# A change to a kernel

A Trainium2 kernel in raw Bass. Each change is traced through the code before it is run; then its result is given, and at the end why.

## The inputs

From the reference program:

~~~python
D_MODEL = 1024
BATCH = 1
SEQ = 512
DEPTH = 1
HEAD_DIM = 64
ROPE_THETA = 10000.0
EPS = 1e-6
NEG_INF = -1e30
DSW_WINDOWS = (128, 512, 2048)
DSW_DILATIONS = (1, 4, 16)
DSW_GROUPS = 3
DSW_HEADS_PER_GROUP = D_MODEL // 128
DSW_HEADS = DSW_GROUPS * DSW_HEADS_PER_GROUP
DSW_QKV_WIDTH = DSW_HEADS * HEAD_DIM
DSW_OUT_WIDTH = DSW_HEADS_PER_GROUP * HEAD_DIM
DIFF_HEADS = D_MODEL // (2 * HEAD_DIM)
DIFF_QK_WIDTH = DIFF_HEADS * 2 * HEAD_DIM
DIFF_V_WIDTH = DIFF_HEADS * 2 * HEAD_DIM
Q_BLOCK = 128
IN_WIDTHS = (DSW_QKV_WIDTH, DSW_QKV_WIDTH, DSW_QKV_WIDTH, DSW_OUT_WIDTH,
             DIFF_QK_WIDTH, DIFF_QK_WIDTH, DIFF_V_WIDTH, DIFF_V_WIDTH,
             2 * D_MODEL)
IN_WIDTH = sum(IN_WIDTHS)
kernel_name = "hybrid_dilated_diff_attention_block"
_drawn_inputs = setup_inputs
def setup_inputs(seed: int = 0) -> dict:
    key = jax.random.key(seed)
    ks = jax.random.split(key, 20)
    D = D_MODEL
    nrm = jax.random.normal
    x = nrm(ks[0], (BATCH, SEQ, D), jnp.float32)
    c = nrm(ks[1], (BATCH, D), jnp.float32)
    positions = (jnp.arange(SEQ, dtype=jnp.int32)[None, :]
                 + jax.random.randint(ks[2], (BATCH, 1), 0, 1024, dtype=jnp.int32))
    w_ada = nrm(ks[3], (DEPTH, D, 3 * D), jnp.float32) * (0.5 * D ** -0.5)
    b_ada = nrm(ks[4], (DEPTH, 3 * D), jnp.float32) * 0.02
    norm_pre = 1.0 + 0.01 * nrm(ks[5], (DEPTH, D), jnp.float32)
    w_in = nrm(ks[6], (DEPTH, D, IN_WIDTH), jnp.float32) * D ** -0.5
    lambda_q1 = nrm(ks[7], (DEPTH, HEAD_DIM), jnp.float32) * 0.1
    lambda_k1 = nrm(ks[8], (DEPTH, HEAD_DIM), jnp.float32) * 0.1
    lambda_q2 = nrm(ks[9], (DEPTH, HEAD_DIM), jnp.float32) * 0.1
    lambda_k2 = nrm(ks[10], (DEPTH, HEAD_DIM), jnp.float32) * 0.1
    diff_subln = 1.0 + 0.01 * nrm(ks[11], (DEPTH, 2 * HEAD_DIM), jnp.float32)
    w_proj_a = nrm(ks[12], (DEPTH, DSW_OUT_WIDTH, D), jnp.float32) * DSW_OUT_WIDTH ** -0.5
    w_proj_b = nrm(ks[13], (DEPTH, DIFF_V_WIDTH, D), jnp.float32) * DIFF_V_WIDTH ** -0.5
    w_out = nrm(ks[14], (DEPTH, D, D), jnp.float32) * D ** -0.5
    norm_post = 1.0 + 0.01 * nrm(ks[15], (DEPTH, D), jnp.float32)
    return {"x": x, "c": c, "positions": positions, "w_ada": w_ada, "b_ada": b_ada,
            "norm_pre": norm_pre, "w_in": w_in, "lambda_q1": lambda_q1, "lambda_k1": lambda_k1,
            "lambda_q2": lambda_q2, "lambda_k2": lambda_k2, "diff_subln": diff_subln,
            "w_proj_a": w_proj_a, "w_proj_b": w_proj_b, "w_out": w_out, "norm_post": norm_post}
def setup_inputs(seed=0):
    import zlib
    import numpy as np
    out = dict(_drawn_inputs(seed))
    spreads = {}
    factors = {'norm_pre': 8.0,
     'lambda_q1': 63.904,
     'lambda_k1': 64.0,
     'lambda_q2': 32.01,
     'lambda_k2': 49.104,
     'diff_subln': 64.0,
     'norm_post': 47.441}
    for name, (base, spread) in spreads.items():
        noise = np.random.default_rng([zlib.crc32(name.encode()), seed]).standard_normal(out[name].shape)
        drawn = base * np.exp(spread * noise) if base else spread * noise
        out[name] = __import__('jax').numpy.asarray(drawn.astype(out[name].dtype))
    for name, factor in factors.items():
        out[name] = (out[name] * factor).astype(out[name].dtype)
    return out
~~~

## The kernel

This version passes the check below. Parts that the changes do not touch are left out, as marked.

~~~python
from contextlib import ExitStack
import numpy as np
import concourse.bass as bass
from concourse import mybir
from concourse.alu_op_type import AluOpType as ALU
ACT = mybir.ActivationFunctionType
F32 = mybir.dt.float32
F32R = mybir.dt.float32r
BF16 = mybir.dt.bfloat16
I32 = mybir.dt.int32
AX_X = mybir.AxisListType.X
P = 128
D = 1024
S = 512
KT = D // P
NT = S // P
HD = 64
BW = 256
EPS = 1e-6
SCALE = HD ** -0.5
# ... lines 21 to 30 left out
N_WIN, N_DIFF = 6, 4
# ... lines 32 to 36 left out
        self.kind, self.which, self.weights, self.col, self.nk = kind, which, weights, col, nk
# ... lines 38 to 40 left out
        self.kind, self.which = block.kind, block.which
# ... lines 42 to 51 left out
def plan():
# ... lines 53 to 73 left out
    tiles, start_tick, tick = [], [], 0
# ... lines 75 to 82 left out
    tiles[1], tiles[2] = tiles[2], tiles[1]
    tiles[1].u, tiles[2].u = 1, 2
# ... lines 85 to 106 left out
    return blocks, tiles, start_tick, end, t0, steps
def build(nc, x, c, positions, w_ada, b_ada, norm_pre, w_in, lambda_q1, lambda_k1, lambda_q2,
          lambda_k2, diff_subln, w_proj_a, w_proj_b, w_out, norm_post, rope_rows, out):
    blocks, tiles, start_tick, END, T0, steps = plan()
    NB = len(blocks)
    def by_tick(items, at):
        found = {}
        for i in items:
            found.setdefault(at(i), []).append(i)
        return lambda t: found.get(t, [])
    tiles_done = by_tick(tiles, lambda t: t.last)
# ... lines 118 to 131 left out
    vt_at = by_tick([t for t in tiles if t.kind == "vt"], lambda t: free_turn(t.last + (1 if t.j else 2)))
# ... lines 133 to 148 left out
    prep_at = lambda t: prep.get(t, [])
# ... lines 150 to 163 left out
    for t in range(LAST_TICK + 1):
# ... lines 165 to 169 left out
            turned_no["ya", tt] = len(turned_no)
        for i in gate_row_at(t):
            turned_no["gate", i] = len(turned_no)
        for tile in vt_at(t):
# ... lines 174 to 179 stand in the diff
    vt_tiles = [t for t in tiles if t.kind == "vt"]
    tanh_no = ordinals(("zd", "za", "ga", "gb"))
    z_no = ordinals(("zd", "za"))
    g_no = ordinals(("ga", "gb"))
# ... lines 184 to 186 left out
    rope_at = by_tick([t for t in tiles if t.kind in "qk"], rope_tick)
    add_tick = lambda t: rope_tick(t) + (t.u >= 4)
    rope_add_at = by_tick([t for t in tiles if t.kind in "qk"], add_tick)
    rope_lo_at = by_tick([t for t in tiles if t.kind in "qk"], lambda t: add_tick(t) + 1)
    MIXED, n = {}, 0
    for t in tiles:
        if t.kind in "ab":
            MIXED[t.u] = n + 1
            n += 2 if t.kind == "b" else 1
    B_MIXED = {2 * t.which + t.j: MIXED[t.u] + 1 for t in tiles if t.kind == "b"}
    G_DONE = {(t.kind[1], t.which, t.j): g_no[t.u] + 1 for t in tiles if t.kind in ("ga", "gb")}
    Z_DONE = {2 * t.which + t.j: z_no[t.u] + 1 for t in tiles if t.kind == "zd"}
    DIFF_S0 = min(s.s for s in steps if s.group == 3)
    A_FIRST = min(t.b for t in tiles if t.kind == "a")
    B_FIRST = min(t.b for t in tiles if t.kind == "b")
    ROWS_AFTER, n = [], 0
    for stage in range(N_WIN):
# ... lines 204 to 207 left out
    for s in steps:
        COPIED_BEFORE[s.s] = n
        n += bool(s.copies)
    mults_of = {}
    for t in tiles:
        if t.kind in "qk":
            mults_of[t.which] = rope_no[t.u]
    v_of = {t.which: v_no[t.u] for t in tiles if t.kind == "v"}
    vt_of = {t.which: t.u for t in tiles if t.kind == "vt"}
    weights = {"in": w_in[0], "pa": w_proj_a[0], "pb": w_proj_b[0], "out": w_out[0]}
    scratch = nc.dram_tensor("window_rows", (N_WIN, S, OW), F32, kind="Internal").ap()
    trig_rows = nc.dram_tensor("trig_rows", (NT, HD // 2, 3, P), F32, kind="Internal").ap()
    with ExitStack() as ctx:
        def sb(name, shape, dt=F32, on=ctx):
            return on.enter_context(nc.sbuf_tensor(name, shape, dt))
        def sem(name):
            return ctx.enter_context(nc.semaphore(name))
        proj = ctx.enter_context(nc.psum_tensor("proj", [P, 4, S], F32))
# ... lines 226 to 228 left out
        def spare(name):
            scope = ExitStack()
            t = sb(name, [P, 4, BW], F32R, scope)
# ... lines 232 to 235 left out
        raw = sb("raw", [P, RAW, 4, BW])
        w_hi = sb("w_hi", [P, 2, KT, BW], F32R)
        w_lo = sb("w_lo", [P, 2, KT, BW], F32R)
        zd = sb("zd", [P, 8, S])
        scope = ExitStack()
        block2_hi = sb("block2_hi", [P, KT, BW], F32R, scope)
# ... lines 242 to 262 left out
        ada = [sb(f"ada_{ch}", [P, KT, 2, BW], on=begin) for ch in range(N_CH - 1)]
# ... lines 264 to 266 left out
        ada.append(sb("ada_last", [P, KT, 2, BW], on=second))
        first_raw = sb("first_raw", [P, RAW, 4, BW], on=second)
# ... lines 269 to 274 left out
        def stage_tensors(parity, on):
            return {
                "q": [sb(f"q_{w}{parity}", [P, 2, S], F32R, on) for w in ("hi", "lo")],
                "k": [sb(f"k_{w}{parity}", [P, 2, S], F32R, on) for w in ("hi", "lo")],
                "v": sb(f"v_{parity}", [P, NT, 2, BW], F32R, on),
# ... lines 280 to 288 left out
        cos_t = sb("cos_t", [P, S], on=early)
        sin_t = sb("sin_t", [P, S], on=early)
# ... lines 291 to 293 left out
        rope_o = sb("rope_o", [P, S], on=early)
# ... lines 295 to 300 left out
        rows_in = sb("rows_in", [P, N_WIN, OW], on=early)
        merged = sb("merged", [P, S], on=early)
        mstat = sb("mstat", [P, 12, 32], on=early)
        mix_in = sb("mix_in", [P, NT, N_WIN, 8], on=early)
# ... lines 305 to 313 left out
        stage_mem = lambda n: odd if n % 2 else even
# ... lines 315 to 333 left out
        const_done = sem("const_done")
        pool_chain = sem("pool_chain")
        h_lo_done = sem("h_lo_done")
        h_lo_pool = sem("h_lo_pool")
# ... lines 338 to 344 stand in the diff
        yd_lo_done = sem("yd_lo_done")
        g_lo_done = sem("g_lo_done")
        act_tanh_c = sem("act_tanh_c")
        act_x_sq = sem("act_x_sq")
# ... lines 349 to 355 left out
        rope_copied = sem("rope_copied")
        rope_hi_done = sem("rope_hi_done")
        v_hi_done = sem("v_hi_done")
# ... lines 359 to 374 left out
        lam_dots = sem("lam_dots")
        silu_done = sem("silu_done")
        first_cos_done = sem("first_cos_done")
        xt_dve = sem("xt_dve")
# ... lines 379 to 385 stand in the diff
        z_done = sem("z_done")
        gate_done = sem("gate_done")
        ab_mixed = sem("ab_mixed")
        max_done = sem("max_done")
# ... lines 390 to 406 left out
        pv_done = sem("pv_done")
# ... lines 408 to 413 left out
        def in_order(dst, tile):
            g = group_of(tile.which)
            if g in (1, 2):
                return [(dst.rearrange("p (c i) -> p i c", c=4),
                         lambda t: t.rearrange("p (i c) -> p i c", c=4))]
            pairs = orders(tile)
            if pairs is None:
                return [(dst, lambda t: t)]
            return [(dst[:, a:b], (lambda t, lo=lo, hi=hi: t[:, lo:hi])) for (a, b), (lo, hi) in pairs]
        def vt_parts(half, tile):
            return stage_mem(tile.which)["v"][:, :, half, tile.j * P:(tile.j + 1) * P]
        def w_place(half):
# ... lines 426 to 428 left out
            if b == 3:
                hi = odd["v"][:].rearrange("p t w e -> p (t w e)")
                lo = odd["k"][1 - h][:].rearrange("p j s -> p (j s)")
                return [w.rearrange("p (k n) -> p k n", k=4) for w in (hi[:, h * 4 * BW:(h + 1) * 4 * BW], lo)]
            if b <= NB:
                return [w[:, b % 2, 4 * h:4 * h + 4, :] for w in (w_hi, w_lo)]
            if b == NB + 1:
                flat = [w[:].rearrange("p m s -> p (m s)") for w in ya]
                return [w[:, h * 4 * BW:(h + 1) * 4 * BW].rearrange("p (k n) -> p k n", k=4) for w in flat]
            flat = [w[:].rearrange("p k s -> p (k s)") for w in (h_hi, h_lo)]
            at = (b - NB - 2) * KT * BW + h * 4 * BW
            return [w[:, at:at + 4 * BW].rearrange("p (k n) -> p k n", k=4) for w in flat]
        PASSES = ((0, 0), (0, 1), (1, 0))
        xt = zd
# ... lines 443 to 445 left out
        def piece_place(kk):
            at = 4 + 2 * (kk % 2)
            return zd[:, at:at + 2, :].rearrange("p a s -> p (a s)")
        def turn_place(k):
            return score[:, k, :] if k < 2 else proj[:, k - 2, :] if k < 6 else turned[:]
# ... lines 451 to 461 left out
                engine.wait_ge(h_lo_done, k + 1 if k < 2 else k - 1)
        def xt_wait(engine, k):
            if k in (4, 5):
                engine.wait_ge(xt_dve, k - 3)
            else:
                engine.wait_ge(xt_act, {6: 1, 2: 2, 7: 3, 3: 4}[k])
        def first_v(i):
            return score[:, i, :].rearrange("p (j e) -> p j e", j=2)
# ... lines 470 to 476 stand in the diff
        def cos_place(tile):
            n = rope_no[tile.u]
# ... lines 479 to 485 stand in the diff
                engine.wait_ge(first_swapped[n // 2], 64)
            else:
                engine.wait_ge(swapped[n % 4], 64 * (n // 4))
        def den0(s):
# ... lines 490 to 494 left out
        def _(sp):
            ada_rows = w_ada[0].rearrange("(a p) (r n) -> p a r n", p=P, r=3)
            def load_ada(ch, kk):
                sp.dma_start(ada[ch][:, kk, :, :], ada_rows[:, kk, 0:2, ch * BW:(ch + 1) * BW]).then_inc(ada_loaded[ch][kk], 16)
            def load_half(n):
# ... lines 500 to 502 left out
                name, col = (blocks[b].weights, blocks[b].col) if b < NB else ("out", (b - NB) * BW)
                src = weights[name].rearrange("(k p) n -> p k n", p=P)[:, 4 * h:4 * h + 4, col:col + BW]
# ... lines 505 to 531 left out
            for i in range(4):
                for table, a in ((cos_t, 2), (sin_t, i % 2)):
# ... lines 534 to 537 left out
            def swap_heads(tile):
                n = rope_no[tile.u]
                sp.wait_ge(rope_copied, n + 1)
                if n >= 6:
                    sp.wait_ge(rope_done, n - 1)
                at, other = rope_place(tile)
                for i in range(4):
                    j = i ^ 1
                    sp.dma_start(other[32 * i:32 * i + 32, :], at[32 * j:32 * j + 32, :]).then_inc(swapped[n % 4], 16)
            def store_rows(stage):
                sp.wait_ge(sums_copied, 4 * (stage + 1))
                dst = scratch[stage]
                if group_of(stage) == 0:
                    sp.dma_start(dst[HD:S - HD, :].rearrange("(t p) f -> p t f", p=P), rows_out[:, 1:NT, :]).then_inc(rows_stored, 16)
                    sp.dma_start(dst[S - HD:S, :], rows_out[0:HD, 0, :]).then_inc(rows_stored, 16)
                    sp.dma_start(dst[0:HD, :], rows_out[HD:P, 0, :]).then_inc(rows_stored, 16)
                else:
                    sp.dma_start(dst.rearrange("(i c) f -> i c f", c=4), rows_out[:]).then_inc(rows_stored, 16)
            next_half = len(prep_at(-1)) + RAW
            for n in range(6, next_half):
                if n == 9:
                    for pair in range(2):
                        sp.wait_ge(rope_copied, 2 * pair + 2)
                        for i in range(4):
                            j = i ^ 1
                            sp.dma_start(zd[32 * i:32 * i + 32, 4 + 2 * pair:6 + 2 * pair, :],
                                         zd[32 * j:32 * j + 32, 2 * pair:2 * pair + 2, :]).then_inc(first_swapped[pair], 16)
# ... lines 565 to 568 left out
                    if tile.kind in "qk":
# ... lines 570 to 604 left out
            for tt in range(NT):
                for n_h, i in enumerate((1, 0)):
                    sp.wait_ge(out_done, 2 * tt + n_h + 1)
                    sp.dma_start(out[0, tt * P:(tt + 1) * P, i * S:(i + 1) * S],
                                 zd[:, 2 * (2 + tt % 2) + i, :]).then_inc(out_stored[tt % 2], 16)
# ... lines 610 to 614 left out
        def _(pool):
# ... lines 616 to 635 left out
            for tt in range(NT):
                pool.wait_ge(act_x_sq, tt + 1)
                link(nc.gpsimd.tensor_scalar(st[:, 4 + tt:5 + tt], st[:, tt:tt + 1], 1.0 / D, EPS, ALU.mult, ALU.add))
                nc.gpsimd.tensor_tensor(st[:, 8 + tt:9 + tt], st[:, 4 + tt:5 + tt], half_c[:, 0:1], ALU.pow).then_inc(x_pow_done, 1)
            def angles():
                pool.wait_ge(pos_loaded, 16 * (NT + 1))
                ts_, tt_ = nc.gpsimd.tensor_scalar, nc.gpsimd.tensor_tensor
                link(nc.gpsimd.tensor_copy(angle, pos.bitcast(I32)))
                link(ts_(angle, angle, rope_c[:, 0:1], None, ALU.mult))
                link(ts_(turns, angle, float(1 / (2 * np.pi)), ROUND, ALU.mult, ALU.add))
                link(ts_(turns, turns, ROUND, None, ALU.subtract))
                for part in TWO_PI:
                    link(ts_(complement, turns, part, None, ALU.mult))
                    link(tt_(angle, angle, complement, ALU.subtract))
# ... lines 650 to 652 left out
                link(ts_(turns, turns, 1.0, None, ALU.add))
                link(tt_(complement, angle, turns, ALU.mult))
                ts_(complement, complement, -1.0, float(np.pi / 2), ALU.mult, ALU.add).then_inc(angle_done, 1)
# ... lines 656 to 663 left out
            def cut_slice(n, k):
                hi, lo = w_place(halves[n])
                nc.gpsimd.tensor_tensor(lo[:, k, :], raw_place(n)[:, k, :], hi.bitcast(F32)[:, k, :],
                                        ALU.subtract).then_inc(w_lo_done, 1)
# ... lines 668 to 677 left out
            for k in (2, 3):
                pool.wait_ge(h_hi_done, k + 1)
                pool.wait_ge(h_f_done, k + 1)
                nc.gpsimd.tensor_tensor(h_lo[:, k, :], h_f[:, k % 2, :], h_hi[:, k, :].bitcast(F32),
                                        ALU.subtract).then_inc(h_lo_pool, 1)
            for part in FIRST_LO[2:]:
                for n, k in part:
                    pool.wait_ge(w_hi_done, n + 1)
                    cut_slice(n, k)
            for half in prep_at(-1)[6:]:
                cut_lo(half)
# ... lines 689 to 696 stand in the diff
                for s in pv_at(t - 1):
                    if s.last and s.group == 3:
                        n = diff_ends.index(s)
                        y = lambda i: ystat[:, i, :]
                        pts, ptt = nc.gpsimd.tensor_scalar, nc.gpsimd.tensor_tensor
                        pool.wait_ge(squares_done, NT * (n + 1))
                        link(pts(y(4), y(3), 1.0 / P, lam[:, 7:8], ALU.mult, ALU.add))
# ... lines 704 to 717 left out
                for tt in mix_at(t - 2):
# ... lines 719 to 722 left out
                    link(nc.gpsimd.tensor_tensor(sum_, part(0), part(1), ALU.add))
                    nc.gpsimd.tensor_tensor(sum_, sum_, part(2), ALU.add).then_inc(merged_done, 1)
                if t == ya_split_tick:
                    for m in range(NT):
                        pool.wait_ge(ya_hi_done, m + 1)
                        nc.gpsimd.tensor_tensor(ya[1][:, m, :], za[:, m, :], ya[0][:, m, :].bitcast(F32),
                                                ALU.subtract).then_inc(ya_lo_done, 1)
                for tile in tiles_done(t - 1):
                    if tile.kind == "b":
                        n = 2 * tile.which + tile.j
                        pool.wait_ge(g_hi_done, n + 1)
                        nc.gpsimd.tensor_tensor(g_lo[:, n, :], gates[:, tile.which % 2, tile.j, :],
                                                g_hi[:, n, :].bitcast(F32), ALU.subtract).then_inc(g_lo_done, 1)
            for tile in tiles_done(LAST_TICK):
                if tile.kind == "b":
                    n = 2 * tile.which + tile.j
                    pool.wait_ge(g_hi_done, n + 1)
                    nc.gpsimd.tensor_tensor(g_lo[:, n, :], gates[:, tile.which % 2, tile.j, :],
                                            g_hi[:, n, :].bitcast(F32), ALU.subtract).then_inc(g_lo_done, 1)
# ... lines 742 to 746 left out
        def _(act):
# ... lines 748 to 759 left out
            def cut_hi(half):
# ... lines 761 to 766 left out
                if 4 <= b <= NB:
                    before = max(t.u for t in tiles if t.b == (b - 2 if b != 4 else 0))
                    act.wait_ge(proj_done, before + 1)
                elif b > NB:
                    act.wait_ge(proj_done, max(t.u for t in tiles if t.kind == ("a" if b == NB + 1 else "gb")) + 1)
                nc.scalar.activation(w_place(half)[0], raw_place(n), ACT.Copy).then_inc(w_hi_done, 1)
            for tt in range(2, NT):
                act.wait_ge(x_pow_done, tt + 1)
                nc.scalar.activation(x_in[:, tt, :], x_in[:, tt, :], ACT.Copy,
                                     scale=st[:, 8 + tt:9 + tt]).then_inc(x_norm_act, 1)
            def keep_x(k):
                act.wait_ge(x_turned, k + 1)
                nc.scalar.activation(xt[:, k, :], turn_place(k), ACT.Copy).then_inc(xt_act, 1)
# ... lines 780 to 819 left out
                h_round(k)
                h_full(k)
            def rope_copy(tile):
                n = rope_no[tile.u]
# ... lines 824 to 830 stand in the diff
                if tile.which >= 2:
                    act.wait_ge(pv_done, last_step[tile.which - 2] + 1)
                act.wait_ge(rope_done, n + 1)
# ... lines 834 to 840 stand in the diff
                if tile.kind in "ab":
                    return
                act.wait_ge(proj_done, tile.u + 1)
                if tile.kind == "vt":
# ... lines 845 to 847 left out
                    nc.scalar.activation(head_sums[:, tile.j, :].rearrange("p (c i) -> p c i", c=4),
                                         bank.rearrange("p (i c) -> p c i", c=4), ACT.Copy).then_inc(vt_copied, 1)
                elif tile.kind == "v":
                    if tile.which >= 2:
                        act.wait_ge(pv_done, last_step[tile.which - 2] + 1)
                    dst = stage_mem(tile.which)["v"]
                    if tile.which == 0:
# ... lines 855 to 861 stand in the diff
                    nc.scalar.activation(za[:, 2 * tile.which + tile.j, :], bank, ACT.Tanh, scale=0.5).then_inc(tanh_done, 1)
                else:
                    slot = gates[:, tile.which % 2, 2 * (tile.kind == "gb") + tile.j, :]
                    if tile.which < 2:
                        act.wait_ge(pv_done, last_step[STAGES - 2] + 1)
                        act.wait_ge(rope_lo_done, mults_of[STAGES - 1] + 1)
# ... lines 868 to 870 left out
                    nc.scalar.activation(slot, bank, ACT.Tanh, scale=0.5).then_inc(tanh_done, 1)
# ... lines 872 to 890 left out
            def turned_hi(s):
# ... lines 892 to 894 left out
                nc.scalar.activation(at_hi[:, s.s % 2, :], turned[:], ACT.Copy).then_inc(t_hi_done, 1)
            def vt_hi(tile):
# ... lines 897 to 899 left out
                nc.scalar.activation(vt_parts(0, tile), turned[:].rearrange("p (c e) -> p c e", c=4),
                                     ACT.Copy).then_inc(vt_hi_done, 1)
# ... lines 902 to 909 left out
            def cut_y(n):
                act.wait_ge(t_read, turned_no["y", diff_ends[n].hd] + 1)
                nc.scalar.activation(yd_at(0, n), zd[:, n, :], ACT.Copy).then_inc(yd_hi_done, 1)
            for pair in range(2):
                cut_hi(halves[6 + pair])
                for tile in tiles[2 * pair:2 * pair + 2]:
# ... lines 916 to 919 left out
            for t in range(8, LAST_TICK + 1):
# ... lines 921 to 938 left out
                if t == ya_split_tick:
                    act.wait_ge(pv_done, last_step[STAGES - 2] + 1)
                    act.wait_ge(t_read, turned_no["ya", NT - 1] + 1)
                    act.wait_ge(rope_lo_done, mults_of[STAGES - 1] + 1)
                    for m in range(NT):
                        nc.scalar.activation(ya[0][:, m, :], za[:, m, :], ACT.Copy).then_inc(ya_hi_done, 1)
# ... lines 945 to 952 left out
                for tile in tiles_done(t):
                    if tile.kind == "b":
# ... lines 955 to 959 left out
                        nc.scalar.activation(g_hi[:, n, :], gates[:, tile.which % 2, tile.j, :], ACT.Copy).then_inc(g_hi_done, 1)
# ... lines 961 to 969 left out
        def _(dve):
# ... lines 971 to 975 left out
            tt_ = nc.vector.tensor_tensor
            ts_ = nc.vector.tensor_scalar
            stt = nc.vector.scalar_tensor_tensor
# ... lines 979 to 983 left out
            tt_(silu_c[:, 1, :], silu_c[:, 0, :], cols[:, 0:KT], ALU.mult).then_inc(silu_done, 1)
# ... lines 985 to 989 left out
            def sum_ada(ch, kk):
# ... lines 991 to 993 left out
                if kk == 0:
                    if ch == 0:
                        dve.wait_ge(silu_done, 1)
                    elif ch == 1:
# ... lines 998 to 1001 left out
                else:
                    dve.wait_ge(ada_used, KT * ch + kk)
                    ins = stt(out=kept if kk == KT - 1 else total, in0=ada[ch][:, kk, :, :],
                              scalar=silu_c[:, 1, kk:kk + 1], in1=total, op0=ALU.mult, op1=ALU.add)
                ins.then_inc(ada_used, 1)
            def modulate(ch):
                ks = slice(2 * ch, 2 * ch + 2)
                at = lambda first: cols[:, first + 2 * ch:first + 2 * ch + 2]
                dve.wait_ge(mod_done, ch + 1)
                link(tt_(ab[:, 0, ks], sums[:, 4 * ch:4 * ch + 2], at(16), ALU.add))
                link(stt(out=ab[:, 0, ks], in0=ab[:, 0, ks], scalar=1.0, in1=at(32), op0=ALU.add, op1=ALU.mult))
                tt_(ab[:, 1, ks], sums[:, 4 * ch + 2:4 * ch + 4], at(8), ALU.add).then_inc(ab_done, 1)
            def h_rest(k):
                dve.wait_ge(h_hi_done, k + 1)
                dve.wait_ge(h_f_done, k + 1)
                tt_(h_lo[:, k, :], h_f[:, k % 2, :], h_hi[:, k, :].bitcast(F32), ALU.subtract).then_inc(h_lo_done, 1)
# ... lines 1018 to 1053 left out
            def lambda_dots():
                dve.wait_ge(small_loaded, 64)
                for i in range(2):
                    link(nc.vector.tensor_tensor_reduce(out=junk[:, 0:HD], in0=lam_in[:, 2 * i, :], in1=lam_in[:, 2 * i + 1, :],
                                                        scale=1.0, scalar=0.0, op0=ALU.mult, op1=ALU.add,
                                                        accum_out=lam[:, i:i + 1]))
                nc.vector.tensor_copy(lam[:, 6:7], lam[:, 0:1]).then_inc(lam_dots, 1)
            def lambda_end():
                dve.wait_ge(act_lam, 1)
                link(tt_(lam[:, 4:5], lam[:, 2:3], lam[:, 3:4], ALU.subtract))
                link(ts_(lam[:, 5:6], lam[:, 4:5], LAMBDA_INIT, -1.0, ALU.add, ALU.mult))
                link(ts_(st[:, 56:57], lam[:, 5:6], -1.0, 1.0, ALU.mult, ALU.max))
                link(tt_(st[:, 56:57], st[:, 56:57], lam[:, 5:6], ALU.max))
# ... lines 1067 to 1071 left out
                link(nc.vector.tensor_copy(dens[:, :, 1, :], lam[:, 5:6].unsqueeze(2).broadcast_to([P, 2, 4])))
                link(ts_(cols[:, 41:42], cols[:, 40:41], 0.5 * (1.0 - LAMBDA_INIT), None, ALU.mult))
            def first_cos(tile):
                n = rope_no[tile.u]
                dve.wait_ge(proj_done, tile.u + 1)
# ... lines 1077 to 1099 stand in the diff
                    ins = tt_(dst, view(cos_place(tile)), view(other), ALU.add)
                ins.then_inc(rope_done, 1)
            def rope_cut(tile):
                n = rope_no[tile.u]
                dve.wait_ge(rope_hi_done, n + 1)
# ... lines 1105 to 1111 stand in the diff
                        v = stage_mem(0)["v"][:, tile.j - 1:tile.j + 1, :, :]
                        tt_(v[:, :, 1, :], first_v(tile.j // 2), v[:, :, 0, :].bitcast(F32), ALU.subtract).then_inc(v_lo_done, 2)
# ... lines 1114 to 1120 stand in the diff
                    stt(out=slot, in0=slot, scalar=1.0, in1=bank, op0=ALU.add, op1=ALU.mult).then_inc(z_done, 1)
                elif tile.kind in ("ga", "gb"):
                    slot = gates[:, tile.which % 2, 2 * (tile.kind == "gb") + tile.j, :]
                    dve.wait_ge(tanh_done, tanh_no[tile.u] + 1)
                    ts_(slot, slot, 0.5, 0.5, ALU.mult, ALU.add).then_inc(gate_done, 1)
                elif tile.kind in "ab":
# ... lines 1127 to 1129 left out
                    tt_(slot, bank, slot, ALU.mult).then_inc(ab_mixed, 1)
                    if tile.kind == "b":
                        dve.wait_ge(ab_mixed, MIXED[tile.u])
                        first = gates[:, tile.which % 2, tile.j, :]
                        tt_(first, first, slot, ALU.add).then_inc(ab_mixed, 1)
            def out_lo(half):
# ... lines 1136 to 1138 left out
                tt_(lo, raw[:, n % RAW, :, :], hi.bitcast(F32), ALU.subtract).then_inc(out_lo_done, 1)
# ... lines 1140 to 1154 left out
            def join(s):
# ... lines 1156 to 1160 left out
                stt(out=probs[:, s.s % 2, 0, :], in0=probs[:, s.s % 2, 1, :], scalar=d[:, 6:7], in1=score[:, 0, :],
                    op0=ALU.mult, op1=ALU.add).then_inc(joined, 1)
            def turned_lo(s):
# ... lines 1164 to 1166 left out
                tt_(at_lo[:, s.s % 2, :], turned[:], at_hi[:, s.s % 2, :].bitcast(F32),
                    ALU.subtract).then_inc(t_read, 1)
            def vt_lo(tile):
                dve.wait_ge(vt_hi_done, vt_no[tile.u] + 1)
                tt_(vt_parts(1, tile), turned[:].rearrange("p (c e) -> p c e", c=4), vt_parts(0, tile).bitcast(F32),
                    ALU.subtract).then_inc(t_read, 1)
            def copy_sums(s):
                dve.wait_ge(pv_done, s.s + 1)
                if s.group == 3:
# ... lines 1176 to 1178 left out
                    at = 2 * P * (s.part % 2)
                    nc.vector.tensor_reduce(head_sums[:, s.hd % 2, s.part * P:(s.part + 1) * P],
                                            sums[:, at:at + 2 * P].rearrange("p (w e) -> p e w", w=2),
                                            AX_X, ALU.add).then_inc(sums_copied, 1)
                elif s.group == 0:
                    nc.vector.tensor_reduce(rows_out[:, 2 * s.part:2 * s.part + 2, (s.head - 1) * HD:(s.head + 1) * HD],
                                            sums[:].rearrange("p (w t e) -> p t e w", w=2, t=2),
                                            AX_X, ALU.add).then_inc(sums_copied, 1)
                else:
                    nc.vector.tensor_reduce(rows_out[:, :, s.head * HD:(s.head + 1) * HD],
                                            sums[:].rearrange("p (t w e) -> p t e w", t=NT, w=2),
                                            AX_X, ALU.add).then_inc(sums_copied, 1)
# ... lines 1191 to 1227 left out
            def gate_merged(tt):
# ... lines 1229 to 1231 left out
                tt_(part, turned[:].rearrange("p (m s) -> p m s", m=NT), part, ALU.mult).then_inc(t_read, 1)
# ... lines 1233 to 1245 left out
            for t in range(8, LAST_TICK + 1):
# ... lines 1247 to 1268 left out
                for kk in piece_at(t):
# ... lines 1270 to 1273 left out
                    else:
                        dve.wait_ge(piece_added, kk)
                        stt(out=gate_row[:], in0=piece, scalar=silu_c[:, 1, kk:kk + 1], in1=gate_row[:],
                            op0=ALU.mult, op1=ALU.add).then_inc(piece_added, 1)
# ... lines 1278 to 1296 left out
                for i in gate_row_at(t):
# ... lines 1298 to 1301 left out
                    tt_(r[:, 0, :], turned[:], r[:, 0, :], ALU.add).then_inc(t_read, 1)
# ... lines 1303 to 1308 left out
                if t > ya_split_tick and n_y < 6:
                    dve.wait_ge(yd_hi_done, n_y + 1)
                    tt_(yd_at(1, n_y), zd[:, n_y, :], yd_at(0, n_y).bitcast(F32), ALU.subtract).then_inc(yd_lo_done, 1)
                    n_y += 1
                for s in y_at(t):
                    if diff_ends.index(s) == 7:
                        for n in (6, 7):
                            dve.wait_ge(yd_hi_done, n + 1)
                            tt_(yd_at(1, n), zd[:, n, :], yd_at(0, n).bitcast(F32), ALU.subtract).then_inc(yd_lo_done, 1)
            dve.wait_ge(yd_lo_done, 8)
            dve.wait_ge(gate_row_done, 1)
            for tt in range(NT):
                if tt >= 2:
                    dve.wait_ge(out_stored[tt % 2], 32)
                for n_h, i in enumerate((1, 0)):
                    dve.wait_ge(out_squares, 2 * tt + n_h + 1)
                    if n_h == 1:
                        link(tt_(st[:, 32 + tt:33 + tt], st[:, 24 + 2 * tt:25 + 2 * tt], st[:, 25 + 2 * tt:26 + 2 * tt], ALU.add))
                        ts_(st[:, 36 + tt:37 + tt], st[:, 32 + tt:33 + tt], 1.0 / D, EPS, ALU.mult, ALU.add).then_inc(out_mean, 1)
# ... lines 1328 to 1332 left out
                for i in (1, 0):
                    at = zd[:, 4 + 2 * (tt % 2) + i, :]
                    stt(out=at, in0=at, scalar=st[:, 40 + tt:41 + tt], in1=zd[:, 2 * (tt % 2) + i, :],
                        op0=ALU.mult, op1=ALU.add).then_inc(out_done, 1)
        @block.tensor
        def _(pe):
            mm = nc.tensor.matmul
            def scores(s):
# ... lines 1341 to 1348 left out
                if s.part == 0 and s.head == 0:
                    pe.wait_ge(rope_lo_done, mults_of[s.stage] + 1)
# ... lines 1351 to 1357 left out
            def twin_scores(s, twin):
                both = (s, twin)
                if s.s == 0:
                    pe.wait_ge(const_done, 2)
                    pe.wait_ge(mask_done, 1)
                    pe.wait_ge(v_lo_done, 4)
                else:
                    pe.wait_ge(exp_done, s.s)
                if s.part == 0:
                    pe.wait_ge(rope_lo_done, mults_of[s.stage] + 1 if s.stage or s.head else 2)
# ... lines 1368 to 1375 left out
                for i in range(n_q):
# ... lines 1377 to 1379 left out
                    elif qt == 0:
# ... lines 1381 to 1383 left out
                    for at, key, n_k in keys:
                        for n, (a, b) in enumerate(PASSES):
                            for one in both:
                                ins = mm(score[:, one.s % 2, i * w + at:i * w + at + n_k],
# ... lines 1388 to 1390 left out
                                if n == 2 and i == n_q - 1 and (at, key, n_k) == keys[-1]:
# ... lines 1392 to 1404 left out
            def pv(s):
                pe.wait_ge(t_read, turned_no["step", s.s] + 1)
                if s.head == 0 and s.part == 0:
                    if s.stage in v_of:
                        pe.wait_ge(v_lo_done, v_of[s.stage] + 1)
# ... lines 1410 to 1413 left out
                v = stage_mem(s.stage)["v"]
# ... lines 1415 to 1454 left out
            def gate_sum(i):
                turn_bank(("gate", i))
                pe.wait_ge(piece_added, KT)
                mm(turned[:], ones[:], gate_row[:, i * S:(i + 1) * S], start=True, stop=True).then_inc(t_filled, 1)
# ... lines 1459 to 1466 stand in the diff
                elif old.kind == "v":
                    pe.wait_ge(v_lo_done, v_no[old.u] + 1)
                elif old.kind == "vt":
                    pe.wait_ge(vt_copied, vt_no[old.u] + 1)
                elif old.kind in ("zd", "za"):
                    pe.wait_ge(z_done, z_no[old.u] + 1)
                elif old.kind in ("ga", "gb"):
                    pe.wait_ge(tanh_done, tanh_no[old.u] + 1)
                else:
                    pe.wait_ge(ab_mixed, MIXED[old.u])
            def products(tile, ks):
                nk = tile.block.nk
                for k in ks:
# ... lines 1480 to 1485 left out
                        pe.wait_ge(ya_lo_done, k + 1)
                    for n, (a, b) in enumerate(PASSES):
                        if tile.kind == "v":
                            dst = bank_of(tile)
# ... lines 1490 to 1496 stand in the diff
                            elif tile.kind == "b":
                                right = yd_at(b, k)
                            else:
                                right = (h_hi, h_lo)[b][:, k, :]
                        ins = mm(dst, left, right, start=k == 0 and n == 0, stop=k == nk - 1 and n == 2,
# ... lines 1502 to 1510 left out
            def modulation(ch):
# ... lines 1512 to 1516 left out
                for i, side in enumerate((1, 0)):
                    for k in range(2):
                        at = 4 * ch + 2 * i + k
                        ins = mm(sums[:, at:at + 1], ada[ch][:, 0, side, k * P:(k + 1) * P], ones[:, 0:1],
# ... lines 1521 to 1527 left out
            def first_products(some, k):
                for n, (a, b) in enumerate(((0, 0), (1, 0), (0, 1))):
                    for tile in some:
# ... lines 1531 to 1536 left out
                        elif n == 1:
# ... lines 1538 to 1542 left out
                        ins = mm(bank_of(tile), left, right, start=k == 0 and n == 0 and (tile.kind != "v" or tile.j % 2 == 0),
# ... lines 1544 to 1557 left out
            qk0, v0 = tiles[0:4], tiles[4:8]
# ... lines 1559 to 1599 left out
            def out_products(tt, b, ks):
                col = (b - NB) * BW
                dst = proj[:, 2 * (tt % 2):2 * (tt % 2) + 2, :].rearrange("p a s -> p (a s)")[:, col:col + BW]
# ... lines 1603 to 1613 left out
            for tt in range(NT):
                if tt < 2:
                    pe.wait_ge(ab_mixed, MIXED[len(tiles) - 4 + 2 * tt + 1])
# ... lines 1617 to 1645 left out
~~~

## The check

Each version is built for the chip and then run in the instruction-level simulator with its race detector on. The run must end, and the outputs must be finite and agree with the reference within bounds. A version can fail by a data race, a semaphore race, a deadlock, NaN or inf, wrong values, a read of memory that it has not written, or a refusal by the build. The simulator fills memory that was never written with NaN and refuses most reads of bytes that still belong to an earlier tile.

## Change 1, to the kernel above

~~~diff
--- before.py
+++ after.py
@@ -174,6 +174,15 @@
             turned_no["vt", tile.u] = len(turned_no)
     def ordinals(kinds):
         return {t.u: n for n, t in enumerate(x for x in tiles if x.kind in kinds)}
+    bank_no, bank_before, n = {}, {}, 0
+    for t in tiles:
+        shares = t.kind == "v" and t.which >= N_WIN and t.j % 2
+        n -= bool(shares)
+        bank_no[t.u] = n % 4
+        if not shares:
+            bank_before[t.u] = max([o.u for o in tiles if o.u < t.u and bank_no.get(o.u) == n % 4 and not (o.which == 0 and o.kind == "v")],
+                                   default=None)
+        n += 1
     rope_no = ordinals("qk")
     v_no = ordinals("v")
     vt_no = ordinals(("vt",))
@@ -338,7 +347,7 @@
         x_pow_done = sem("x_pow_done")
         w_lo_done = sem("w_lo_done")
         out_lo_done = sem("out_lo_done")
-        rope_cos_done = sem("rope_cos_done")
+        rope_pool_done = sem("rope_pool_done")
         pow_done = sem("pow_done")
         merged_done = sem("merged_done")
         ya_lo_done = sem("ya_lo_done")
@@ -379,7 +388,7 @@
         x_norm_done = sem("x_norm_done")
         ab_done = sem("ab_done")
         ada_used = sem("ada_used")
-        rope_sin_done = sem("rope_sin_done")
+        rope_dve_done = sem("rope_dve_done")
         rope_done = sem("rope_done")
         rope_lo_done = sem("rope_lo_done")
         v_lo_done = sem("v_lo_done")
@@ -470,7 +479,7 @@
         def bank_of(tile):
             if tile.kind == "v" and tile.which == 0:
                 return score[:, tile.j // 2, (tile.j % 2) * BW:(tile.j % 2 + 1) * BW]
-            return proj[:, tile.u % 4, 0:BW] if tile.kind == "v" else proj[:, tile.u % 4, :]
+            return proj[:, bank_no[tile.u], (tile.j % 2) * BW:(tile.j % 2 + 1) * BW] if tile.kind == "v" else proj[:, bank_no[tile.u], :]
         def rope_place(tile):
             n = rope_no[tile.u]
             return (zd[:, n, :], zd[:, 4 + n, :]) if n < 4 else (rope_x2[:, n % 2, :], rope_s2[:, n % 2, :])
@@ -479,7 +488,7 @@
             return first_cos_x[:, n, :] if n < 4 else rope_place(tile)[0]
         def rope_sum(tile):
             n = rope_no[tile.u]
-            return zd[:, n, :] if n < 4 else rope_o[:]
+            return zd[:, n, :] if n < 4 else bank_of(tile) if tile.which >= N_WIN else rope_o[:]
         def swapped_wait(engine, tile):
             n = rope_no[tile.u]
             if n < 4:
@@ -689,8 +698,11 @@
             for t in range(8, LAST_TICK + 1):
                 for tile in rope_at(t) if t >= 12 else []:
                     swapped_wait(pool, tile)
-                    at = rope_place(tile)[0]
-                    nc.gpsimd.tensor_tensor(at, at, cos_t[:], ALU.mult).then_inc(rope_cos_done, 1)
+                    at, other = rope_place(tile)
+                    if tile.which >= N_WIN:
+                        nc.gpsimd.tensor_tensor(other, other, sin_t[:], ALU.mult).then_inc(rope_pool_done, 1)
+                    else:
+                        nc.gpsimd.tensor_tensor(at, at, cos_t[:], ALU.mult).then_inc(rope_pool_done, 1)
                 for half in prep_at(t):
                     if half[0] < NB:
                         cut_lo(half)
@@ -824,7 +836,7 @@
                 act.wait_ge(proj_done, tile.u + 1)
                 if n >= 6:
                     act.wait_ge(rope_done, n - 1)
-                nc.scalar.activation(rope_place(tile)[0], proj[:, tile.u % 4, :], ACT.Copy,
+                nc.scalar.activation(rope_place(tile)[0], proj[:, bank_no[tile.u], :], ACT.Copy,
                                      scale=SCALE if tile.kind == "q" else 1.0).then_inc(rope_copied, 1)
             def rope_cut(tile):
                 n = rope_no[tile.u]
@@ -834,7 +846,7 @@
                 dst = stage_mem(tile.which)[tile.kind][0]
                 nc.scalar.activation(dst[:, tile.j, :], rope_sum(tile), ACT.Copy).then_inc(rope_hi_done, 1)
             def leave_bank(tile):
-                bank = proj[:, tile.u % 4, :]
+                bank = proj[:, bank_no[tile.u], :]
                 if tile.kind in "qk":
                     rope_copy(tile)
                     return
@@ -855,7 +867,7 @@
                         if tile.j % 2:
                             nc.scalar.activation(dst[:, tile.j - 1:tile.j + 1, 0, :], first_v(tile.j // 2), ACT.Copy).then_inc(v_hi_done, 2)
                     else:
-                        nc.scalar.activation(dst[:, tile.j, 0, :], bank[:, 0:BW], ACT.Copy).then_inc(v_hi_done, 1)
+                        nc.scalar.activation(dst[:, tile.j, 0, :], bank_of(tile), ACT.Copy).then_inc(v_hi_done, 1)
                 elif tile.kind == "zd":
                     nc.scalar.activation(zd[:, 2 * tile.which + tile.j, :], bank, ACT.Tanh, scale=0.5).then_inc(tanh_done, 1)
                 elif tile.kind == "za":
@@ -1077,23 +1089,32 @@
                 dve.wait_ge(rope_copied, n + 1)
                 if n == 0:
                     dve.wait_ge(trig_loaded, 128)
-                stt(out=cos_place(tile), in0=proj[:, tile.u % 4, :], scalar=SCALE if tile.kind == "q" else 1.0, in1=cos_t[:],
+                stt(out=cos_place(tile), in0=proj[:, bank_no[tile.u], :], scalar=SCALE if tile.kind == "q" else 1.0, in1=cos_t[:],
                     op0=ALU.mult, op1=ALU.mult).then_inc(first_cos_done, 1)
             def rope_turn(tile):
                 n = rope_no[tile.u]
+                if tile.which >= N_WIN:
+                    dve.wait_ge(rope_copied, n + 1)
+                    bank = bank_of(tile)
+                    stt(out=bank, in0=bank, scalar=SCALE if tile.kind == "q" else 1.0, in1=cos_t[:],
+                        op0=ALU.mult, op1=ALU.mult).then_inc(rope_dve_done, 1)
+                    return
                 swapped_wait(dve, tile)
                 if n == 0:
                     dve.wait_ge(trig_loaded, 128)
                 at, other = rope_place(tile)
-                tt_(other, other, sin_t[:], ALU.mult).then_inc(rope_sin_done, 1)
+                tt_(other, other, sin_t[:], ALU.mult).then_inc(rope_dve_done, 1)
             def rope_add(tile):
                 n = rope_no[tile.u]
                 at, other = rope_place(tile)
-                dve.wait_ge(rope_sin_done, n + 1)
+                dve.wait_ge(rope_dve_done, n + 1)
                 if n < 4:
                     dve.wait_ge(first_cos_done, n + 1)
                 else:
-                    dve.wait_ge(rope_cos_done, n - 3)
+                    dve.wait_ge(rope_pool_done, n - 3)
+                if tile.which >= N_WIN:
+                    tt_(rope_sum(tile), bank_of(tile), other, ALU.add).then_inc(rope_done, 1)
+                    return
                 if n > 4:
                     dve.wait_ge(rope_lo_done, n)
                 for dst, view in in_order(rope_sum(tile), tile):
@@ -1105,7 +1126,7 @@
                 hi, lo = stage_mem(tile.which)[tile.kind]
                 tt_(lo[:, tile.j, :], rope_sum(tile), hi[:, tile.j, :].bitcast(F32), ALU.subtract).then_inc(rope_lo_done, 1)
             def leave_bank(tile):
-                bank = proj[:, tile.u % 4, :]
+                bank = proj[:, bank_no[tile.u], :]
                 if tile.kind == "v" and tile.which == 0:
                     if tile.j % 2:
                         dve.wait_ge(v_hi_done, v_no[tile.u] + 1)
@@ -1114,7 +1135,7 @@
                 elif tile.kind == "v":
                     dve.wait_ge(v_hi_done, v_no[tile.u] + 1)
                     v = stage_mem(tile.which)["v"]
-                    tt_(v[:, tile.j, 1, :], bank[:, 0:BW], v[:, tile.j, 0, :].bitcast(F32), ALU.subtract).then_inc(v_lo_done, 1)
+                    tt_(v[:, tile.j, 1, :], bank_of(tile), v[:, tile.j, 0, :].bitcast(F32), ALU.subtract).then_inc(v_lo_done, 1)
                 elif tile.kind in ("zd", "za"):
                     slot = (zd if tile.kind == "zd" else za)[:, 2 * tile.which + tile.j, :]
                     dve.wait_ge(tanh_done, tanh_no[tile.u] + 1)
@@ -1459,8 +1480,12 @@
             def bank_free(u):
                 if u < 8:
                     return
-                old = tiles[u - (8 if u < 12 else 4)]
-                if old.kind in "qk":
+                if u not in bank_before:
+                    return
+                old = tiles[bank_before[u]]
+                if old.kind in "qk" and old.which >= N_WIN:
+                    pe.wait_ge(rope_lo_done, rope_no[old.u] + 1)
+                elif old.kind in "qk":
                     pe.wait_ge(rope_copied, rope_no[old.u] + 1)
                     if old.u < 4:
                         pe.wait_ge(first_cos_done, rope_no[old.u] + 1)
@@ -1490,7 +1515,7 @@
                             left = (h_hi, h_lo)[a][:, k, tile.j * P:(tile.j + 1) * P]
                             right = w[b][:, k % 4, :]
                         else:
-                            dst = proj[:, tile.u % 4, :]
+                            dst = proj[:, bank_no[tile.u], :]
                             left = w[a][:, k % 4, tile.j * P:(tile.j + 1) * P]
                             if tile.kind == "a":
                                 right = ya[b][:, k, :]
~~~

### Trace

1. The hunks, in order.
- `bank_no`, `bank_before`: a new map from tile to `proj` bank. An odd-`j` "v" tile with `which >= N_WIN` shares the bank of the tile before it.
- `rope_cos_done` becomes `rope_pool_done`; `rope_sin_done` becomes `rope_dve_done`.
- `bank_of`: every "v" tile takes columns `(j % 2) * BW` onward of `proj[:, bank_no]`.
- `rope_sum`: the PSUM bank itself for diff stages, in place of `rope_o`.
- Pool: for diff stages `other *= sin_t` in place of `at *= cos_t`.
- ACT `rope_copy`, `leave_bank`: bank index; the v hi copy reads `bank_of(tile)`.
- DVE `first_cos`: bank index. `rope_turn`: diff tiles scale the bank by cos in place. `rope_add`: diff tiles add `other` into the bank and skip `wait_ge(rope_lo_done, n)`. `leave_bank`: v lo reads `bank_of(tile)`.
- PE `bank_free`: previous user from `bank_before`, early return for sharers, wait on `rope_lo_done` for diff q/k.
- PE `products`: bank index.

2. Numbering. `proj` is `[P, 4, S]` fp32, 512 columns, so each index is one 2 KiB bank. Until the first sharer `n` equals `u`, and `bank_no = u % 4`. For u = 8..11 the candidates on the same bank are u-4 and u-8; `qk0, v0 = tiles[0:4], tiles[4:8]` makes u-4 a stage-0 "v", which is excluded, so `bank_before` = 0..3, the old `u - 8`. From u = 12 until the first sharer it is u-4. For u < 8 `bank_free` returns first, so `default=None` is never indexed. The window stages keep their waits.

3. A diff stage's v tiles. `left` is indexed `tile.j * P` over S = 512, so j runs 0..3. With j0 at count n: j0 gets bank n % 4, columns 0:256. j1 does `n -= 1`, gets the same bank, columns 256:512, and has no entry in `bank_before`. j2 and j3 repeat this on bank (n+1) % 4. This assumes the four are consecutive in `tiles`; the plan lines are left out. The next tile on that bank takes the `max` u, the odd tile, and waits `v_lo_done >= v_no + 1`, which covers both halves since DVE is one in-order queue. That edge closes.

4. Does the sharer's `start=True` spoil its partner's sum? `products` sets `start=k == 0 and n == 0` for every tile, unlike `first_products`, which limits it to even j for "v" tiles. The Trainium skill, page "PSUM — Partial Sum Buffer", says a first matmul clears the written-bits of the whole bank, not the data. If j0 has issued all `nk` steps before j1 starts, j0's columns are finished and stay readable. If the two overlap in ticks, j0's next matmul overwrites its sum. The lines that set `start_tick` are left out; the step stays open.

5. Does PE write j1's half while ACT or DVE reads j0's half of the same bank?
- PE: j0's last matmul raises `proj_done` to u+1. For j1, `if u not in bank_before: return`, so PE issues j1's matmuls into columns 256:512 with no bank wait.
- ACT: `act.wait_ge(proj_done, tile.u + 1)`, then for `which >= 2` `pv_done`, then `activation(dst[:, tile.j, 0, :], bank_of(tile), ACT.Copy)` reads columns 0:256 of that bank, all 128 partitions.
- DVE: `wait_ge(v_hi_done, v_no + 1)`, then reads the same columns for the lo part.
- For j0 the wait value is u+1, met by j0's own products. Nothing printed makes it u+2. PE, for j1, waits on neither `v_hi_done` nor `v_lo_done`.
- The stage-0 pair shows the guarded form: `if tile.j % 2:` copies `first_v(tile.j // 2)` only after the odd tile's `proj_done`, incrementing by 2. The diff-stage branch copies each j separately.
The same PSUM page states that a TensorE write and a ScalarE or VectorE read on one bank and quadrant collide even at disjoint columns, and that the guard must go by bank. So the read of j0 and the 8 × 3 = 24 matmuls of j1 are unordered on one bank. This first occurs at stage 6, tiles j0 and j1, and again for j2 and j3, in each diff stage. A PSUM bank conflict follows from the printed lines.

6. The other direction: ACT's copy of j1 against DVE's lo read of j0, same bank. ACT's j1 copy waits for `proj_done >= u+2` and `pv_done`; DVE's j0 read waits for `v_hi_done`. No printed wait orders ACT's j1 read after `v_lo_done` for j0. Two engines reading one bank also collide by that page, a second possible conflict in the same place.

7. Diff q/k chain in the bank. ACT `rope_copy` reads the bank and raises `rope_copied` to n+1. DVE `rope_turn` waits n+1, then `stt(out=bank, in0=bank, in1=cos_t)`: one PSUM input, fp32 write, legal. The scale is applied once on each path, by ACT for `at` and by `stt` for the bank. `rope_add` waits `rope_dve_done >= n+1`, which orders the same-engine read after the write, and `rope_pool_done >= n-3`; one PSUM input and `other` in SBUF. ACT `rope_cut` waits `rope_done >= n+1`; DVE `rope_cut` waits `rope_hi_done >= n+1`; PE reuses the bank after `rope_lo_done >= n+1`. Each hand-over has its semaphore.

8. Counts. Each tile with n ≥ 4 raises `rope_pool_done` once in either branch, so tile 4 gives 1 = n-3. Each tile raises `rope_dve_done` once. Pool touches only `other` and `sin_t`, both SBUF, after `swapped_wait`. `swap_heads` refills `other` for n after `rope_done >= n-1`, the add of tile n-2 on the same slot. `rope_copy` rewrites `at` after the same value; the add of n-2 follows Pool's multiply, which follows the swap's completion, so the DMA's read of `at` is covered.

9. The skipped `wait_ge(rope_lo_done, n)` protected `rope_o`, which diff tiles no longer write. The skipped `in_order` matters only if `orders(tile)` is not `None` for group 3; those lines are left out.

10. Could the later wait hang? The bank of a q/k tile u is now held until `rope_lo_at`, two ticks after `rope_tick`. Tile u+4 waits for it. A cycle would close if DVE or ACT waited, ahead of `rope_cut` in its queue, on PE work behind that wait. The order inside the tick loops and `rope_tick` are left out, so a hang is possible and unshown.

11. Window-stage "v" tiles with odd j now use columns 256:512 of their own bank; writer and both readers go through `bank_of`, so they agree.

12. Weighing. The bank conflict of step 5 needs no particular schedule: the ordering edge is missing in the printed lines, and it ranks first. Step 6 lies at the same tiles. The hang of step 10 and the overwritten sum of step 4 depend on omitted lines and rank below. The forecast is a PSUM bank conflict at the first diff stage's v pair, reported as a data race.

Verdict before the run: it fails with a data race (chance of passing: 22 in 100).

### Result

The version failed with a data race.

~~~text
PsumBankConflict: PSUM bank conflict (core 0): Activation READ(proj) and the earlier PE WRITE(proj) both use PSUM bank 0, partitions 0-31, and nothing orders them: the earlier instruction is PE instruction #2070 and engine Activation is only synchronized with PE instructions through #2050.
Prior Instruction I-7240 :  PE Matmult out=[dt.float32@proj_set+256:[[2048, 128], [1, 256]]] in=[dt.float32r@w_lo_set+1536:[[4096, 128], [1, 256]], dt.float32r@h_hi_set+3200:[[4096, 128], [1, 128]]] start_tensor_calc=False stop_tensor_calc=False tile_size=(128, 128) tile_position=(0, 0) 
Current Instruction I-2192 : ACT Activation wait:S[pv_done]>=28 out=[dt.float32r@v_0_set:[[2048, 128], [1, 256]]] in=[dt.float32@proj_set:[[2048, 128], [1, 256]], 0, 1, 0] func=ActivationFunctionType.Copy  update:S[v_hi_done]++1
~~~

## Trying a fix

Step 5 found this. `proj_set+256` under `h_hi_set+3200` (k = 6, j = 1) is PE #2070, writing the odd half; ACT, holding `pv_done>=28`, reads the even half, synchronized only through #2050. Reading both halves after the odd tile also closes step 6's ACT-against-DVE pair.

~~~diff
--- before.py
+++ after.py
@@ -867,6 +867,9 @@
                         if tile.j % 2:
                             nc.scalar.activation(dst[:, tile.j - 1:tile.j + 1, 0, :], first_v(tile.j // 2), ACT.Copy).then_inc(v_hi_done, 2)
-                    else:
+                    elif tile.which < N_WIN:
                         nc.scalar.activation(dst[:, tile.j, 0, :], bank_of(tile), ACT.Copy).then_inc(v_hi_done, 1)
+                    elif tile.j % 2:
+                        nc.scalar.activation(dst[:, tile.j - 1:tile.j + 1, 0, :], bank.rearrange("p (j e) -> p j e", j=2),
+                                             ACT.Copy).then_inc(v_hi_done, 2)
                 elif tile.kind == "zd":
                     nc.scalar.activation(zd[:, 2 * tile.which + tile.j, :], bank, ACT.Tanh, scale=0.5).then_inc(tanh_done, 1)
@@ -1133,4 +1136,10 @@
                         v = stage_mem(0)["v"][:, tile.j - 1:tile.j + 1, :, :]
                         tt_(v[:, :, 1, :], first_v(tile.j // 2), v[:, :, 0, :].bitcast(F32), ALU.subtract).then_inc(v_lo_done, 2)
+                elif tile.kind == "v" and tile.which >= N_WIN:
+                    if tile.j % 2:
+                        dve.wait_ge(v_hi_done, v_no[tile.u] + 1)
+                        v = stage_mem(tile.which)["v"][:, tile.j - 1:tile.j + 1, :, :]
+                        tt_(v[:, :, 1, :], bank.rearrange("p (j e) -> p j e", j=2), v[:, :, 0, :].bitcast(F32),
+                            ALU.subtract).then_inc(v_lo_done, 2)
                 elif tile.kind == "v":
                     dve.wait_ge(v_hi_done, v_no[tile.u] + 1)
~~~

The odd tile's `proj_done` covers both writers, and DVE waits for ACT's paired copy, so all three uses of the bank are ordered. Increments of 2 keep the totals that `bank_free` and `pv` wait for, and no wait is added, so this patch should bring no hang. Step 10's longer hold on q/k banks and step 4's clearing by the second `start` rest on left-out lines and keep the chance moderate. Chance of passing: 70 in 100.

The patched version passed the check.

The pass confirms that one copy per pair, taken after the odd tile, closes the conflict; it does not test the ACT and DVE hunks apart, nor step 6's pair alone, and the patched version was not run on a chip. It cures the fault and keeps the shared banks. It gives up the overlap of the even half's copies with the odd tile's products.

## Why change 1 failed

The rule is from the Trainium skill, page "PSUM — Partial Sum Buffer": two engines on one bank and quadrant collide even at disjoint columns. Before the change each diff-stage "v" tile had bank `tile.u % 4` to itself, and `bank_free` made the bank's next tile wait on `v_lo_done`.

On a chip an overlap would raise `PSUM_COLLISION`, status 1004, with mostly wrong reads (not run).

The trace in hindsight. Step 5 decided it. Step 1 is too wide: "every "v" tile takes columns `(j % 2) * BW` onward of `proj[:, bank_no]`"; tiles with `which == 0` return from `bank_of` earlier and stay in `score`. Step 11 is too wide in the same way: it does not hold for stage 0. Step 10's "Tile u+4 waits for it" holds only where no sharing "v" tile comes between, since `bank_no` counts a sharing pair once.

Step 3's consecutive tiles and step 5's `nk` of 8 rested on left-out lines; the run bears out that j0 and j1 share a bank. The patched version keeps the `start` flags, the skipped `in_order` and the `rope_lo_done` wait, so the doubts of steps 4, 9 and 10 did not fail it in the simulator. Step 6's conflict was not reported; the patch removes it.

To carry over. When a change packs two matmul outputs into column halves of one PSUM bank, check that every ACT or DVE read of either half is ordered, before or after, against every matmul that writes the same quadrants of the bank, not only against its own half's, and that the two readers are ordered against each other. Reading after the last matmul is one way; holding back the other half's matmuls until the reads are done is another.
